# Reordering of GLU work in the convolution phase, and of the router prefix sums, embedding products and PSUM evacuations at the start of the MoE phase

A Trainium2 kernel in raw Bass, reviewed for correctness before it was run.

## The reference

~~~python
import jax, jax.numpy as jnp
from jax import lax
import numpy as np
D_MODEL = 1024
BATCH = 1
SEQ = 256
DEPTH = 2
N_MIXERS = 2
N_CONV = (DEPTH + 1) // 2
N_NSA = DEPTH // 2
CONV_WIDTH = 31
HEAD_DIM = 64
N_HEADS = D_MODEL // HEAD_DIM
N_KV = 4
GROUP = N_HEADS // N_KV
CMP_BLOCK = 32
CMP_STRIDE = 16
CMP_HIDDEN = 256
SLC_BLOCK = 64
N_SEL = 16
WINDOW = 512
Q_BLOCK = 32
ROPE_THETA = 10000.0
NSA_IN = N_HEADS * HEAD_DIM + 6 * N_KV * HEAD_DIM + 3 * N_HEADS
N_GROUPS = 4
EXPERTS_PER_GROUP = 8
N_EXPERTS = N_GROUPS * EXPERTS_PER_GROUP
EXPERT_TOPK = 2
D_EXPERT = 512
EXPERT_BLOCK = 256
PLE_DIM = 256
EPS = 1e-6
NEG = -1e30
kernel_name = "hybrid_conv_nsa_hmoe_ple"
def rms_norm(x, g):
    xf = x.astype(jnp.float32)
    y = xf * lax.rsqrt(jnp.mean(xf * xf, axis=-1, keepdims=True) + EPS)
    return (y * g.astype(jnp.float32)).astype(x.dtype)
def layer_norm(x, g, b):
    xf = x.astype(jnp.float32)
    mu = jnp.mean(xf, axis=-1, keepdims=True)
    var = jnp.mean(jnp.square(xf - mu), axis=-1, keepdims=True)
    y = (xf - mu) * lax.rsqrt(var + EPS)
    return (y * g.astype(jnp.float32) + b.astype(jnp.float32)).astype(x.dtype)
def rope(x, pos):
    half = x.shape[-1] // 2
    inv = 1.0 / (ROPE_THETA ** (jnp.arange(half, dtype=jnp.float32) / half))
    ang = pos.astype(jnp.float32)[..., None] * inv
    cos = jnp.cos(ang)[:, :, None, :]
    sin = jnp.sin(ang)[:, :, None, :]
    xf = x.astype(jnp.float32)
    x1, x2 = xf[..., :half], xf[..., half:]
    return jnp.concatenate([x1 * cos - x2 * sin, x2 * cos + x1 * sin], axis=-1).astype(x.dtype)
def masked_softmax(s, mask):
    p = jax.nn.softmax(jnp.where(mask, s, NEG), axis=-1)
    return p * mask
def conv_module(xn, w_pw1, b_pw1, w_dw, b_dw, ln_g, ln_b, w_pw2, b_pw2):
    u = xn @ w_pw1 + b_pw1
    a, g = jnp.split(u, 2, axis=-1)
    u = a * jax.nn.sigmoid(g)
    u = lax.conv_general_dilated(
        u, w_dw[:, None, :].astype(u.dtype), window_strides=(1,),
        padding=[(CONV_WIDTH - 1, 0)], dimension_numbers=("NWC", "WIO", "NWC"),
        feature_group_count=u.shape[-1]) + b_dw
    u = jax.nn.silu(layer_norm(u, ln_g, ln_b))
    return u @ w_pw2 + b_pw2
def compress(x, pe, w1, w2):
    B, T, G, dh = x.shape
    xr = x.reshape(B, T // CMP_STRIDE, CMP_STRIDE, G, dh)
    blocks = jnp.concatenate([xr[:, :-1], xr[:, 1:]], axis=2)
    blocks = blocks + pe[None, None, :, None, :]
    blocks = jnp.transpose(blocks, (0, 1, 3, 2, 4)).reshape(B, -1, G, CMP_BLOCK * dh)
    return jax.nn.gelu(blocks @ w1) @ w2
def nsa_attention(xn, positions, w_in, q_norm, k_norm, cmp_pe, cmp_w1, cmp_w2, w_out):
    B, T, _ = xn.shape
    H, G, R, dh = N_HEADS, N_KV, GROUP, HEAD_DIM
    HD, KD = H * dh, G * dh
    NC = T // CMP_STRIDE - 1
    NS = T // SLC_BLOCK
    NQ = T // Q_BLOCK
    n_sel = min(N_SEL, NS)
    a = SLC_BLOCK // CMP_STRIDE
    b = CMP_BLOCK // CMP_STRIDE
    scale = HEAD_DIM ** -0.5
    proj = xn @ w_in
    q = proj[..., :HD].reshape(B, T, H, dh)
    kv = proj[..., HD:HD + 6 * KD].reshape(B, T, 6, G, dh)
    gate = jax.nn.sigmoid(proj[..., HD + 6 * KD:].astype(jnp.float32)).reshape(B, T, G, R, 3)
    q = rope(rms_norm(q, q_norm), positions)
    k_s = rope(rms_norm(kv[:, :, 2], k_norm[1]), positions)
    k_w = rope(rms_norm(kv[:, :, 4], k_norm[2]), positions)
    kc = compress(kv[:, :, 0], cmp_pe[0], cmp_w1[0], cmp_w2[0])
    kc = rope(rms_norm(kc, k_norm[0]), positions[:, CMP_BLOCK - 1::CMP_STRIDE])
    vc = compress(kv[:, :, 1], cmp_pe[1], cmp_w1[1], cmp_w2[1])
    to_g = lambda t: jnp.moveaxis(t, 2, 1)
    kc, vc = to_g(kc), to_g(vc)
    ks_blk = to_g(k_s).reshape(B, G, NS, SLC_BLOCK, dh)
    vs_blk = to_g(kv[:, :, 3]).reshape(B, G, NS, SLC_BLOCK, dh)
    pad_w = ((0, 0), (0, 0), (WINDOW, 0), (0, 0))
    kw_pad = jnp.pad(to_g(k_w), pad_w)
    vw_pad = jnp.pad(to_g(kv[:, :, 5]), pad_w)
    q_chunks = jnp.moveaxis(jnp.transpose(q.reshape(B, T, G, R, dh), (0, 2, 3, 1, 4))
                            .reshape(B, G, R, NQ, Q_BLOCK, dh), 3, 0)
    g_chunks = jnp.moveaxis(jnp.transpose(gate, (0, 2, 3, 1, 4))
                            .reshape(B, G, R, NQ, Q_BLOCK, 3), 3, 0)
    cmp_end = CMP_STRIDE * jnp.arange(NC) + CMP_BLOCK - 1
    blk = jnp.arange(NS)
    bi = jnp.arange(B)[:, None, None, None]
    gi = jnp.arange(G)[None, :, None, None]
    def block_fn(args):
        qc, gc, c = args
        t0 = c * Q_BLOCK
        tq = t0 + jnp.arange(Q_BLOCK)
        s = jnp.einsum('bgrqd,bgkd->bgrqk', qc, kc, preferred_element_type=jnp.float32) * scale
        p_c = masked_softmax(s, cmp_end[None, :] <= tq[:, None])
        o_c = jnp.einsum('bgrqk,bgkd->bgrqd', p_c.astype(vc.dtype), vc)
        imp = p_c.sum(axis=2)
        imp = jnp.pad(imp, ((0, 0), (0, 0), (0, 0), (0, a * NS + a + b - NC)))
        p_slc = sum(imp[..., m + n: m + n + a * NS: a] for m in range(a) for n in range(b))
        cur = tq // SLC_BLOCK
        forced = (blk[None, :] == 0) | (blk[None, :] == cur[:, None]) | (blk[None, :] == cur[:, None] - 1)
        valid = blk[None, :] * SLC_BLOCK <= tq[:, None]
        score = jnp.where(forced, jnp.inf, jnp.where(valid, p_slc, -jnp.inf))
        _, idx = lax.top_k(score, n_sel)
        k_sel = ks_blk[bi, gi, idx].reshape(B, G, Q_BLOCK, n_sel * SLC_BLOCK, dh)
        v_sel = vs_blk[bi, gi, idx].reshape(B, G, Q_BLOCK, n_sel * SLC_BLOCK, dh)
        kpos = (idx[..., None] * SLC_BLOCK + jnp.arange(SLC_BLOCK)).reshape(B, G, Q_BLOCK, -1)
        mask_s = (kpos <= tq[None, None, :, None])[:, :, None]
        s = jnp.einsum('bgrqd,bgqkd->bgrqk', qc, k_sel, preferred_element_type=jnp.float32) * scale
        p_s = masked_softmax(s, mask_s)
        o_s = jnp.einsum('bgrqk,bgqkd->bgrqd', p_s.astype(v_sel.dtype), v_sel)
        kw = lax.dynamic_slice_in_dim(kw_pad, t0, WINDOW + Q_BLOCK, axis=2)
        vw = lax.dynamic_slice_in_dim(vw_pad, t0, WINDOW + Q_BLOCK, axis=2)
        kpos_w = t0 - WINDOW + jnp.arange(WINDOW + Q_BLOCK)
        mask_w = ((kpos_w[None, :] <= tq[:, None]) & (kpos_w[None, :] > tq[:, None] - WINDOW)
                  & (kpos_w[None, :] >= 0))
        s = jnp.einsum('bgrqd,bgkd->bgrqk', qc, kw, preferred_element_type=jnp.float32) * scale
        p_w = masked_softmax(s, mask_w)
        o_w = jnp.einsum('bgrqk,bgkd->bgrqd', p_w.astype(vw.dtype), vw)
        o = gc[..., 0:1] * o_c + gc[..., 1:2] * o_s + gc[..., 2:3] * o_w
        return o.astype(qc.dtype)
    out = lax.map(block_fn, (q_chunks, g_chunks, jnp.arange(NQ)))
    out = jnp.transpose(out, (1, 0, 4, 2, 3, 5)).reshape(B, T, HD)
    return out @ w_out
def hier_moe(xn, w_rg, b_rg, w_re, b_re, w_gate, w_up, w_down):
    B, T, D = xn.shape
    N = B * T
    xf = xn.reshape(N, D)
    lg = (xf @ w_rg + b_rg).astype(jnp.float32)
    pg = jax.nn.softmax(lg, axis=-1)
    pg_sel, grp = lax.top_k(pg, 1)
    le = (xf @ w_re + b_re).astype(jnp.float32).reshape(N, N_GROUPS, EXPERTS_PER_GROUP)
    le_g = jnp.take_along_axis(le, grp[:, :, None], axis=1)[:, 0]
    top_v, top_i = lax.top_k(le_g, EXPERT_TOPK)
    wts = jax.nn.softmax(top_v, axis=-1) * pg_sel
    eid = grp * EXPERTS_PER_GROUP + top_i
    A = N * EXPERT_TOPK
    e_flat = eid.reshape(A)
    tok = jnp.repeat(jnp.arange(N), EXPERT_TOPK)
    w_flat = wts.reshape(A)
    order = jnp.argsort(e_flat)
    e_s = e_flat[order]
    counts = jnp.zeros((N_EXPERTS,), jnp.int32).at[e_flat].add(1)
    pc = (counts + EXPERT_BLOCK - 1) // EXPERT_BLOCK * EXPERT_BLOCK
    ends = jnp.cumsum(pc)
    starts = jnp.cumsum(counts) - counts
    dest = (ends - pc)[e_s] + jnp.arange(A) - starts[e_s]
    n_blocks = -(-A // EXPERT_BLOCK) + N_EXPERTS
    P = n_blocks * EXPERT_BLOCK
    slot_tok = jnp.zeros((P,), jnp.int32).at[dest].set(tok[order])
    slot_w = jnp.zeros((P,), jnp.float32).at[dest].set(w_flat[order])
    blk_e = jnp.minimum(jnp.searchsorted(ends, jnp.arange(n_blocks) * EXPERT_BLOCK, side='right'),
                        N_EXPERTS - 1)
    xb = xf[slot_tok].reshape(n_blocks, EXPERT_BLOCK, D)
    def expert_block(args):
        xblk, e = args
        h = jax.nn.silu(xblk @ w_gate[e]) * (xblk @ w_up[e])
        return h @ w_down[e]
    yb = lax.map(expert_block, (xb, blk_e)).reshape(P, D)
    out = jnp.zeros((N, D), yb.dtype).at[slot_tok].add(yb * slot_w[:, None].astype(yb.dtype))
    return out.reshape(B, T, D)
def setup_inputs(seed: int = 0) -> dict:
    key = jax.random.key(seed)
    ks = iter(jax.random.split(key, 40))
    D, F = D_MODEL, D_EXPERT
    def nrm(shape, fan_in):
        return jax.random.normal(next(ks), shape, jnp.float32) * (fan_in ** -0.5)
    def gain(shape):
        return 1.0 + 0.02 * jax.random.normal(next(ks), shape, jnp.float32)
    def small(shape, s=0.02):
        return s * jax.random.normal(next(ks), shape, jnp.float32)
    x = jax.random.normal(next(ks), (BATCH, SEQ, D), jnp.float32)
    p = jax.random.normal(next(ks), (DEPTH, BATCH, SEQ, PLE_DIM), jnp.float32)
    offset = jax.random.randint(next(ks), (BATCH, 1), 0, 1024, dtype=jnp.int32)
    positions = (offset + jnp.arange(SEQ, dtype=jnp.int32)[None, :]).astype(jnp.int32)
    return {
        "x": x, "p": p, "positions": positions,
        "g_mix": gain((DEPTH, D)), "g_ffn": gain((DEPTH, D)), "g_ple": gain((DEPTH, D)),
        "conv_w_pw1": nrm((N_CONV, D, 2 * D), D), "conv_b_pw1": small((N_CONV, 2 * D)),
        "conv_w_dw": nrm((N_CONV, CONV_WIDTH, D), CONV_WIDTH), "conv_b_dw": small((N_CONV, D)),
        "conv_ln_g": gain((N_CONV, D)), "conv_ln_b": small((N_CONV, D)),
        "conv_w_pw2": nrm((N_CONV, D, D), D), "conv_b_pw2": small((N_CONV, D)),
        "nsa_w_in": nrm((N_NSA, D, NSA_IN), D),
        "nsa_q_norm": gain((N_NSA, HEAD_DIM)), "nsa_k_norm": gain((N_NSA, 3, HEAD_DIM)),
        "nsa_cmp_pe": small((N_NSA, 2, CMP_BLOCK, HEAD_DIM), 0.1),
        "nsa_cmp_w1": nrm((N_NSA, 2, CMP_BLOCK * HEAD_DIM, CMP_HIDDEN), CMP_BLOCK * HEAD_DIM),
        "nsa_cmp_w2": nrm((N_NSA, 2, CMP_HIDDEN, HEAD_DIM), CMP_HIDDEN),
        "nsa_w_out": nrm((N_NSA, N_HEADS * HEAD_DIM, D), N_HEADS * HEAD_DIM),
        "moe_w_rg": nrm((DEPTH, D, N_GROUPS), D), "moe_b_rg": small((DEPTH, N_GROUPS), 0.01),
        "moe_w_re": nrm((DEPTH, D, N_EXPERTS), D), "moe_b_re": small((DEPTH, N_EXPERTS), 0.01),
        "moe_w_gate": nrm((DEPTH, N_EXPERTS, D, F), D), "moe_w_up": nrm((DEPTH, N_EXPERTS, D, F), D),
        "moe_w_down": nrm((DEPTH, N_EXPERTS, F, D), F),
        "ple_w_proj": nrm((DEPTH, PLE_DIM, D), PLE_DIM), "ple_w_gate": nrm((DEPTH, D, D), D),
    }
def reference(x, p, positions, g_mix, g_ffn, g_ple, conv_w_pw1, conv_b_pw1, conv_w_dw, conv_b_dw,
              conv_ln_g, conv_ln_b, conv_w_pw2, conv_b_pw2, nsa_w_in, nsa_q_norm, nsa_k_norm,
              nsa_cmp_pe, nsa_cmp_w1, nsa_cmp_w2, nsa_w_out, moe_w_rg, moe_b_rg, moe_w_re, moe_b_re,
              moe_w_gate, moe_w_up, moe_w_down, ple_w_proj, ple_w_gate):
    h = x
    for i in range(DEPTH):
        xn = rms_norm(h, g_mix[i])
        j = i // N_MIXERS
        if i % N_MIXERS == 0:
            h = h + conv_module(xn, conv_w_pw1[j], conv_b_pw1[j], conv_w_dw[j], conv_b_dw[j],
                                conv_ln_g[j], conv_ln_b[j], conv_w_pw2[j], conv_b_pw2[j])
        else:
            h = h + nsa_attention(xn, positions, nsa_w_in[j], nsa_q_norm[j], nsa_k_norm[j],
                                  nsa_cmp_pe[j], nsa_cmp_w1[j], nsa_cmp_w2[j], nsa_w_out[j])
        h = h + hier_moe(rms_norm(h, g_ffn[i]), moe_w_rg[i], moe_b_rg[i], moe_w_re[i], moe_b_re[i],
                         moe_w_gate[i], moe_w_up[i], moe_w_down[i])
        gate = jax.nn.sigmoid(rms_norm(h, g_ple[i]) @ ple_w_gate[i])
        h = h + gate * (p[i] @ ple_w_proj[i])
    return h
_drawn_inputs = setup_inputs
def setup_inputs(seed=0):
    import zlib
    import numpy as np
    out = dict(_drawn_inputs(seed))
    spreads = {}
    factors = {'g_ple': 8.0, 'nsa_q_norm': 8.0, 'nsa_k_norm': 8.0, 'moe_b_rg': 2.769, 'moe_b_re': 4.107}
    for name, (base, spread) in spreads.items():
        noise = np.random.default_rng([zlib.crc32(name.encode()), seed]).standard_normal(out[name].shape)
        drawn = base * np.exp(spread * noise) if base else spread * noise
        out[name] = __import__('jax').numpy.asarray(drawn.astype(out[name].dtype))
    for name, factor in factors.items():
        out[name] = (out[name] * factor).astype(out[name].dtype)
    return out
~~~

## The kernel before

This version passed the check below.

Parts that the change does not touch are left out, as marked.

~~~python
from contextlib import ExitStack
import numpy as np
import concourse.bass as bass
from concourse import mybir
ALU = mybir.AluOpType
ACT = mybir.ActivationFunctionType
F32 = mybir.dt.float32
I32 = mybir.dt.int32
AX = mybir.AxisListType
P = 128
DEPTH = 2
D = 1024
T = 256
NT = T // P
KD = D // P
TAPS = 31
HEADS, DH, NKV = 16, 64, 4
CMP_STRIDE, CMP_BLOCK, CMP_HID = 16, 32, 256
NC_ = T // CMP_STRIDE - 1
NG, NE, NEG_E = 4, 32, 8
F = 512
SLOTS = 32
Q4 = D // 4
EPS = 1e-6
NEG = -1e30
BIGI = 1000.0
MAGIC = 12582912.0
TWO_PI = (6.28125, 1.9350051879882812e-3, 3.0199159819567e-7)
PI_LO = 3.1415925
PW1_PARTS = ((0, 1), (1, 2), (2, 4), (4, 8))
PE_TAPS, STACK = 16, 4
RUNS = PE_TAPS // STACK
DVE_TAPS = TAPS - PE_TAPS
GLU_AHEAD = 4
XW = T + STACK * (RUNS - 1)
N_VEC, N_MISC, N_ROT, N_ATT = 7, 1 + 8 + 6, 5, 3
SCALE = DH ** -0.5
ROPE_THETA = 10000.0
ACC = 0
BGU, BGX, BHT, BY = 4, 5, 6, 7
HELD = NE // 2
H_DVE = [0, 4, 6, 10, 14, 16, 20]
H_ACT = [0, 0, 2, 2, 2, 4, 4]
HN_AT = [1, 2, None, 3, 4, None]
RS_BEFORE = [0, 2, 4, 6, 9, 11]
ROW_MIX, ROW_FFN, ROW_PLE, ROW_BPW1, ROW_BDW, ROW_LNG, ROW_LNB, NROWS = 0, 16, 32, 48, 64, 72, 80, 88
def build(nc, x, p, positions, g_mix, g_ffn, g_ple, conv_w_pw1, conv_b_pw1, conv_w_dw, conv_b_dw,
          conv_ln_g, conv_ln_b, conv_w_pw2, conv_b_pw2, nsa_w_in, nsa_q_norm, nsa_k_norm,
          nsa_cmp_pe, nsa_cmp_w1, nsa_cmp_w2, nsa_w_out, moe_w_rg, moe_b_rg, moe_w_re, moe_b_re,
          moe_w_gate, moe_w_up, moe_w_down, ple_w_proj, ple_w_gate, inv_freq, out):
    with ExitStack() as ctx:
        def sb(name, shape, dt=F32):
            return ctx.enter_context(nc.sbuf_tensor(name, shape, dt))
        def sem(name):
            return ctx.enter_context(nc.semaphore(name))
        PS = ctx.enter_context(nc.psum_tensor("PS", [P, 8, 512], F32))
        ring = sb("ring", [P, 2, 12288])
        wb = sb("wb", [P, 3, 4096])
        h = sb("h", [P, NT, D])
        hn = sb("hn", [P, NT, D])
        xnT = sb("xnT", [P, KD, T])
        ppw = sb("ppw", [P, 4096])
        ident = sb("ident", [P, P])
        ones = sb("ones", [P, P])
        upper = sb("upper", [P, P])
        cmask = sb("cmask", [P, 2, P])
        vecT = sb("vecT", [P, NROWS])
        g8 = sb("g8", [P, 2, 8])
        wr = sb("wr", [P, DEPTH, KD, NG + NE])
        rowb = sb("rowb", [P, DEPTH * (NG + NE)])
        rstd = sb("rstd", [P, 2, NT])
        iot = sb("iot", [P, 32])
        ioti = sb("ioti", [P, 32], I32)
        iot256 = sb("iot256", [P, 32])
        iote = sb("iote", [P, 32])
        diot = sb("diot", [P, 32])
        thr = sb("thr", [P, 7])
        extc = sb("extc", [P, 1])
        nhalf = sb("nhalf", [P, 1])
        colp = sb("colp", [P, 1])
        stk = sb("stk", [P, 32])
        xtot = sb("xtot", [P, 1])
        tab = sb("tab", [P, 2, NE], I32)
        A = sb("arena", [P, 4400])
        off = [0]
        def carve(n):
            a = off[0]
            off[0] += n
            assert off[0] <= 4400, off[0]
            return A[:, a:a + n]
        srow = carve(512).rearrange("p (a t) -> p a t", a=2)
        wrow = carve(512).rearrange("p (a t) -> p a t", a=2)
        eqr = carve(512).rearrange("p (a t) -> p a t", a=2)
        wT = [carve(256) for _ in range(2)]
# ... lines 95 to 124 left out
        O12 = rt(128).rearrange("p (k t e) -> p k t e", k=2, t=2)
        Cc = rt(64).rearrange("p (t e) -> p t e", t=2)
        excmp = rt(8)[:, 0:7]
        sm = rt(32).rearrange("p (n t) -> p n t", t=2)
# ... lines 129 to 172 left out
        posi = sb("posi", [P, 4], I32)
        pp = ppw[:, 0:2048].rearrange("p (t d) -> p t d", t=NT)
        wproj = ppw[:, 2048:4096].rearrange("p (c d) -> p c d", c=2)
        pin = ppw[:, 0:512].rearrange("p (t d) -> p t d", t=NT)
# ... lines 177 to 183 left out
        WB = [wb[:, i, :] for i in range(3)]
        R0 = [ring[:, 0, 4096 * i:4096 * (i + 1)] for i in range(3)]
        R1 = [ring[:, 1, 4096 * i:4096 * (i + 1)] for i in range(3)]
        HX = [xnT[:, :, :].rearrange("p k q -> p (k q)"), h[:, :, :].rearrange("p t d -> p (t d)")]
# ... lines 188 to 191 left out
        S = ring[:, 1, :]
# ... lines 193 to 199 left out
        OT = S[:, 0:2048].rearrange("p (k q) -> p k q", k=8)
# ... lines 201 to 227 left out
        pw1_mm, sig_ok, glu_ok, conv_ok, lnmm, ln_c, ln_sq, ln_r, silu_ok, out_mm = [
            sem(s) for s in ("pw1_mm", "sig_ok", "glu_ok", "conv_ok", "lnmm", "ln_c", "ln_sq",
                             "ln_r", "silu_ok", "out_mm")]
        ptr, pT_ok, pp_mm, pp_ok = sem("ptr"), sem("pT_ok"), sem("pp_mm"), sem("pp_ok")
        rt_mm, rt_d, rt_e, rt_c, rt_pf, rt_s, rt_row, row_dve, row_act, tab_ok = [
            sem(s) for s in ("rt_mm", "rt_d", "rt_e", "rt_c", "rt_pf", "rt_s", "rt_row", "row_dve",
# ... lines 234 to 240 left out
        XN = ("x_sel", "x_ga", "x_xg", "x_xt", "x_xgT", "x_gu", "x_sil", "x_h", "x_ht", "x_hT", "x_y", "x_ysb", "x_done", "x_wT")
        X = {n: sem(n) for n in XN}
# ... lines 243 to 259 left out
        def _(sp):
# ... lines 261 to 276 left out
            def experts(L):
# ... lines 278 to 291 left out
                if L == 0:
                    sp.wait_ge(pp_ok, 4)
                    for i, v in enumerate((nsa_q_norm[0:1, :], nsa_k_norm[0, 1:2, :], nsa_k_norm[0, 2:3, :], nsa_k_norm[0, 0:1, :])):
                        sp.dma_start(gn[:, i, :], v.broadcast_to([P, DH])).then_inc(rot_in, 16)
# ... lines 296 to 372 left out
        def _(pe):
# ... lines 374 to 386 left out
            def xnT_ready(a, k, t):
                pe.wait_ge(xt_dve if k < 4 else xt_act, 2 * a + t + 1)
            def tokens_out(w, bank, t, done, a=None, lhs=xnT, start=True):
                for k in range(KD):
                    if a is not None:
# ... lines 392 to 395 left out
            def embeddings_T(L):
# ... lines 397 to 400 left out
                i.then_inc(ptr, 1)
            def embedding_product(L, n, t, c):
                i = pe.matmul(PS[:, 2 * n + t, :], pT2[:, c, t * P:(t + 1) * P],
                              wproj[:, c, 512 * n:512 * (n + 1)], start=(c == 0), stop=(c == 1))
                if c == 1:
                    i.then_inc(pp_mm, 1)
            def router_product(L, t):
                a = 3 * L + 1
                o = PS[:, BGU, 64 * t:64 * t + 36]
                if t == 0:
                    xnT_ready(a, 0, 0)
                    pe.matmul(o, ones[0:1, :], rowb[0:1, 36 * L:36 * (L + 1)], start=True, stop=False)
                for k in range(KD):
                    xnT_ready(a, k, t)
# ... lines 415 to 438 left out
            def pivot_sum():
                pe.wait_ge(conv_ok, 1)
                pe.matmul(PS[:, 6, T:2 * T], ones[:, :], cT[:, 0, :], start=True, stop=True).then_inc(lnmm, 1)
            for c in range(KD):
                part = (0, 1, 2, 2, 3, 3, 3, 3)[c]
# ... lines 444 to 463 left out
            pe.wait_ge(ln_acc, 2 * (KD - 3))
            pe.matmul(PS[:, 6, 0:T], ones[:, :], lsum[:, 0, :], start=True, stop=False)
            pe.matmul(PS[:, 7, 0:T], ones[:, :], lsum[:, 1, :], start=True, stop=False)
            for c in range(KD - 2, KD):
                pe.wait_ge(conv_ok, c + 1)
                i = pe.matmul(PS[:, 6, 0:T], ones[:, :], cT[:, c, :], start=False, stop=(c == KD - 1))
            i.then_inc(lnmm, 1)
            for c in range(KD - 2, KD):
                pe.wait_ge(ln_sq, c + 1)
                i = pe.matmul(PS[:, 7, 0:T], ones[:, :], sqb[c % 2], start=False, stop=(c == KD - 1))
            i.then_inc(lnmm, 1)
            for t in range(NT):
# ... lines 476 to 480 left out
                    if (t, n) == (1, 1):
                        pe.wait_ge(pT_ok, 1)
                        norm_T(1, 0)
                    for k in range(KD):
                        pe.wait_ge(silu_ok, KD * t + k + 1)
                        i = pe.matmul(PS[:, 2 * n + t, :], xnT[:, k, t * P:(t + 1) * P], dense(PW2[n])[:, k, :],
                                      start=(k == 0), stop=(k == KD - 1))
                    i.then_inc(out_mm, 1)
            def gather(lhs, between=None):
                for t in range(NT):
                    if t == 1 and between is not None:
                        between()
                    rows = hn[:, t, :].rearrange("q (p j c) -> q j p c", j=4, c=2)
                    for j in range(4):
                        i = pe.matmul(PS[32 * j:32 * j + 32, BGX, 0:Q4].rearrange("q (p c) -> q p c", c=2), lhs[:, t, :], rows[:, j],
                                      start=(t == 0), stop=(t == NT - 1))
                return i
            def xg_T():
                for c in range(2):
                    i = pe.transpose(PS[:, BGX, Q4 + P * c:Q4 + P * (c + 1)], xg[:, c::2], ident[:, :])
                return i
            def gate_up(s, xT):
                for k in range(8):
                    for j in range(4):
                        w = w_gu(s)[:, j // 2, :, :]
                        i = pe.matmul(PS[32 * j:32 * j + 32, BGU, 0:256].rearrange("q (p c) -> q p c", c=2), xT[:, k, :],
                                      w[:, k, :].rearrange("q (p h c) -> q h p c", h=2, c=2)[:, j % 2],
                                      start=(k == 0), stop=(k == 7))
                return i
            def h_T():
                pe.sem_inc(pe_step, 1)
                for c in range(2):
                    i = pe.transpose(PS[:, BHT, 64 * c:64 * (c + 1)], hh[64:128, c::2], ident[64:128, 64:128])
                return i
            def down(s):
                for q in range(4):
                    f, c = q // 2, q % 2
                    for j in range(4):
                        i = pe.matmul(PS[32 * j:32 * j + 32, BY, 0:Q4], hT[:, c, 32 * f:32 * f + 32],
                                      w_dn(s)[:, f, c, Q4 * j:Q4 * (j + 1)], start=(q == 0), stop=(q == 3))
                return i
            def scatter(w):
                for t in range(NT):
                    for j in range(4):
                        i = pe.matmul(PS[:, ACC + j, 256 * t:256 * (t + 1)], w[32 * j:32 * j + 32, t * P:(t + 1) * P],
                                      ysb[32 * j:32 * j + 32, :], start=False, stop=False, skip_group_check=True)
                return i
            def moe(L):
                a = 3 * L + 1
                pe.wait_ge(pT_ok, L + 1)
                pe.wait_ge(h_dve, H_DVE[a] - 2)
                embedding_product(L, 0, 0, 0)
                norm_T(a, 1)
                pe.wait_ge(misc_in, 16 * N_MISC)
                router_product(L, 0)
                router_product(L, 1)
                embedding_product(L, 0, 0, 1)
                for n, t in ((0, 1), (1, 0)):
                    for c in range(2):
                        embedding_product(L, n, t, c)
                embedding_product(L, 1, 1, 0)
                pe.wait_ge(const_ok, 2)
                pe.wait_ge(rt_c, 2 * L + 1)
                for t in range(NT):
                    pe.matmul(PS[:, 6, 32 * t:32 * t + 32], ones[0:1, :], iote[0:1, :], start=True, stop=False)
                    if t == 1:
                        pe.matmul(PS[:, 6, 32:64], ones[:, :], Cc[:, 0, :], start=False, stop=False)
                    i = pe.matmul(PS[:, 6, 32 * t:32 * t + 32], upper[:, :], Cc[:, t, :], start=False, stop=True)
                i.then_inc(rt_pf, 1)
                for t in range(NT):
                    i = pe.matmul(PS[0:32, 4, 256:257], Cc[:, t, :], ones[:, 0:1], start=(t == 0), stop=(t == NT - 1))
                i.then_inc(rt_pf, 1)
                def rows(v, bk):
                    for t in range(NT):
                        for s in range(2):
                            i = pe.matmul(PS[:, bk, (2 * s + t) * P:(2 * s + t + 1) * P],
                                          v[:, t, s:s + 1].broadcast_to([P, P]), ident[:, :], start=True, stop=True)
                    return i
                def extra_rounds():
                    pe.wait_ge(rt_c, 2 * L + 2)
                    pe.matmul(PS[0:1, 4, 320:352], extc[0:32, :], upper[0:32, 0:32], start=True, stop=True)
                    pe.matmul(PS[0:1, 4, 384:416], extc[0:32, :], ident[0:32, 0:32], start=True, stop=True).then_inc(rt_row, 1)
                g0 = (NE + 1) * L
                pe.wait_ge(xt_act, 2 * a + 2)
                pe.wait_ge(rt_s, 2 * L + 2)
                rows(S4, 6).then_inc(rt_row, 1)
                pe.wait_ge(hn_act, HN_AT[a])
                pe.wait_ge(sel_ok, (NE + 2) * L + 1)
                gather(sel[0], between=extra_rounds).then_inc(ga_mm, 1)
                embedding_product(L, 1, 1, 1)
                pe.wait_ge(xg_ok, g0 + 1)
                xg_T().then_inc(xt_mm, 1)
                rows(W4, 7).then_inc(rt_row, 1)
                def one_expert(it, s):
                    n = it * 2 + (s + NE * L + 1)
                    gi = it * 2 + (s + g0 + 2)
                    ld = it * 16 + 16 * (NE // 2 * L + 1)
                    e = it * 2 + s
                    pe.wait_ge(tab_ok, L + 1)
                    more = pe.value_load(tab[0:1, 0, bass.ds(e, 1)], min_val=0, max_val=7)
                    with pe.If(more > 0):
                        before = pe.value_load(tab[0:1, 1, bass.ds(e, 1)], min_val=0, max_val=64)
                        pe.wait_ge(xgT_ok, gi - 1)
                        pe.wait_ge(row_act, L + 1)
                        pe.wait_ge(row_dve, L + 1)
                        pe.wait_ge(acc_ok, 4 * (L + 1))
                        pe.sem_inc(pe_step, 1)
                        with pe.Fori(0, more) as r:
                            c = before + r + 1
                            pe.wait_ge(X["x_sel"], c)
                            gather(xsel).then_inc(X["x_ga"], 1)
                            pe.wait_ge(X["x_xg"], c)
                            xg_T().then_inc(X["x_xt"], 1)
                            pe.wait_ge(X["x_xgT"], c)
                            pe.wait_ge(gu_in[s], ld * 2)
                            gate_up(s, xxgT).then_inc(X["x_gu"], 1)
                            pe.wait_ge(X["x_h"], c)
                            h_T().then_inc(X["x_ht"], 1)
                            pe.wait_ge(X["x_hT"], c)
                            pe.wait_ge(dn_in[s], ld)
                            down(s).then_inc(X["x_y"], 1)
                            pe.wait_ge(X["x_wT"], c)
                            pe.wait_ge(X["x_ysb"], c)
                            scatter(xwT).then_inc(X["x_done"], 1)
                    pe.wait_ge(gu_in[s], ld * 2)
                    pe.wait_ge(xgT_ok, gi - 1)
                    gate_up(s, xgT).then_inc(gu_mm, 1)
                    pe.wait_ge(sel_ok, it * 2 + (s + (NE + 2) * L + 2))
                    gather(sel[1 - s]).then_inc(ga_mm, 1)
                    pe.wait_ge(row_dve, L + 1)
                    pe.wait_ge(h_ok, n)
                    h_T().then_inc(ht_mm, 1)
                    pe.wait_ge(row_act, L + 1)
                    pe.wait_ge(dn_in[s], ld)
                    pe.wait_ge(hT_ok, n)
                    down(s).then_inc(y_mm, 1)
                    pe.wait_ge(xg_ok, gi)
                    xg_T().then_inc(xt_mm, 1)
                    pe.wait_ge(wT_ok, gi - 1)
                    pe.wait_ge(y_ok, n)
                    pe.wait_ge(acc_ok, 4 * (L + 1))
                    scatter(wT[s]).then_inc(wT_free, 1)
                with pe.Fori(0, NE // 2) as it:
                    one_expert(it, 0)
# ... lines 625 to 680 left out
            def mlp_out():
# ... lines 682 to 689 left out
                for c in range(2):
                    for g in range(4):
                        for q in range(4):
                            i = pe.matmul(PS[32 * q:32 * q + NC_, 1, 256 + 64 * g:256 + 64 * g + 64], h1T[:, c, 64 + NC_ * g:64 + NC_ * (g + 1)],
                                          w2c[:, 1, c, :], start=(c == 0 and g == 0), stop=(c == 1), skip_group_check=True)
                i.then_inc(kc_mm, 1)
            def k_T(b):
# ... lines 697 to 718 left out
            def scores(hp):
# ... lines 720 to 722 left out
                for t in range(NT):
                    for i_ in range(2):
                        r = slice(64 * i_, 64 * i_ + 64)
                        i = pe.matmul(PS[:, 2 * t + i_, 0:256 * (t + 1)], qT[r, hp, t * P:(t + 1) * P],
                                      kT[r, :, g, 0:P * (t + 1)], start=True, stop=True)
                i.then_inc(s_mm, 1)
            def probs_T(hp):
# ... lines 730 to 741 left out
            def pv(hp):
# ... lines 743 to 747 left out
                for s in range(2):
                    for kb in range(2):
                        for i_ in range(2):
                            o = i_ * 768 + s * 384
                            rhs = pT[:, hp % 2, o:o + 256] if kb == 0 else pT[:, hp % 2, o + 256:o + 384]
                            pe.matmul(PS[64 * i_:64 * i_ + 64, 7, 128 * kb:256], vv[:, kb, s, 64 * g:64 * g + 64], rhs,
                                      start=(s == 0 and kb == 0), stop=False, skip_group_check=True)
                for i_ in range(2):
                    hd = 2 * hp + i_
                    r = slice(32 * (hd % 4), 32 * (hd % 4) + NC_)
                    i = pe.matmul(PS[64 * i_:64 * i_ + 64, 7, 0:256], vcr[r, g, :], PcT[r, hd // 4, :],
                                  start=False, stop=True, skip_group_check=True)
                i.then_inc(o_mm, 1)
            pe.wait_ge(kcT_ok, 2)
# ... lines 762 to 764 left out
            for hp in range(8):
                for t in range(NT):
                    i = pe.matmul(PS[:, 7, 256 * t + 32 * hp:256 * t + 32 * hp + 32], qT[:, hp, t * P:(t + 1) * P],
                                  kcB[:, hp // 2, :, :].rearrange("p u n -> p (u n)"), start=True, stop=True)
            i.then_inc(sc_mm, 1)
            scores(1)
# ... lines 771 to 796 left out
        def _(pool):
# ... lines 798 to 804 left out
            link(g.affine_select(out=ident[:, :], in_=ident[:, :], compare_op=ALU.not_equal, fill=1.0, base=0,
                                 pattern=[[-1, P]], channel_multiplier=1))
            link(g.memset(ones[:, :], 1.0))
            link(g.memset(nhalf[:, :], -0.5))
            link(g.affine_select(out=upper[:, :], in_=ones[:, :], compare_op=ALU.is_gt, fill=0.0, base=0,
                                 pattern=[[1, P]], channel_multiplier=-1))
            link(g.memset(cmask[:, :, :], 0.0))
# ... lines 812 to 882 left out
            link(g.tensor_scalar(iot256[:, :], iot[:, :], 256.0, None, ALU.add))
            link(g.tensor_scalar(iote[:, :], iot[:, :], 256.0, None, ALU.mult))
            link(g.tensor_scalar(diot[:, :], iot[:, :], -1.0, float(NE), ALU.mult, ALU.add))
            g.tensor_scalar(thr[:, :], iot[:, 1:8], float(SLOTS), None, ALU.mult).then_inc(const_ok, 1)
# ... lines 887 to 940 left out
        def _(act):
# ... lines 942 to 969 left out
            def fill2(dst, src):
                act.dma_start(dst, src, allow_slow_non_contiguous=True).then_inc(misc_in, 16)
            def router_loads(L):
                fill2(wr[:, L, :, 0:NG], moe_w_rg[L].rearrange("(k p) n -> p k n", p=P))
# ... lines 974 to 978 left out
                    fill2(posi[:, t:t + 1], positions[0:1, t * P:(t + 1) * P].rearrange("o q -> q o"))
                for g in range(NKV):
                    fill2(posi[NC_ * g:NC_ * (g + 1), 2:3],
                          positions[0:1, CMP_BLOCK - 1:T:CMP_STRIDE].rearrange("o q -> q o"))
            def squares(c):
                if c < 3:
                    act.wait_ge(ln_c, c + 1)
                else:
                    act.wait_ge(conv_ok, c + 1)
                if c >= 2:
                    act.wait_ge(ln_acc, 2 * max(c - 2, 1))
                nc.scalar.activation(sqb[c % 2], cT[:, c, :], ACT.Square).then_inc(ln_sq, 1)
            for r, v in ((ROW_MIX, g_mix), (ROW_FFN, g_ffn), (ROW_PLE, g_ple), (ROW_BPW1, conv_b_pw1),
                         (ROW_BDW, conv_b_dw), (ROW_LNG, conv_ln_g), (ROW_LNB, conv_ln_b)):
                rows = v.shape[0] * v.shape[1] // P
                act.dma_start(prow[r:r + rows, 0:P], v.rearrange("l (r c) -> (l r) c", c=P)).then_inc(vec_in, 16)
            act.dma_start(wdw_rows, conv_w_dw[0]).then_inc(wdw_in, 16)
            fill2(g8[:, :, :], g_ffn.rearrange("l (p k) -> p l k", k=8))
            norm(0, ROW_MIX)
            for c in range(KD):
                act.wait_ge(pw1_mm, c + 1)
                if c >= 2:
                    act.wait_ge(glu_ok, c - 1)
                nc.scalar.activation(sgm[c % 2], PS[:, c % 4, T:2 * T], ACT.Sigmoid,
                                     bias=vecT[:, ROW_BPW1 + 8 + c:ROW_BPW1 + 9 + c]).then_inc(sig_ok, 1)
                if c == 0:
                    act.wait_ge(vec_ok, 2)
                    for j in range(STACK):
                        for q in range(4):
                            i = nc.scalar.copy(wst[32 * j:32 * j + 32, q, :, :],
                                               wdw[32 * q:32 * q + 32, :, DVE_TAPS + j::STACK])
                    i.then_inc(xst_act, 1)
                if c >= 3:
                    squares(c - 3)
                if c >= 2:
                    act.wait_ge(tap_mm, c - 1)
                act.wait_ge(glu_ok, c + 1)
                for j in range(STACK):
                    for q in range(4):
                        i = nc.scalar.copy(xst[c % 2][32 * j:32 * j + 32, q, :],
                                           cv0[32 * q:32 * q + 32, c, DVE_TAPS + j:DVE_TAPS + j + XW])
                i.then_inc(xst_act, 1)
                if c == 5:
                    router_loads(0)
            for c in range(KD - 3, KD):
                squares(c)
            act.wait_ge(root_in, 1)
            nc.scalar.activation(var, var, ACT.Sqrt).then_inc(root_ok, 1)
            for t in range(NT):
                for c in range(KD):
                    act.wait_ge(ln_r, KD * t + c + 1)
                    q = slice(t * P, (t + 1) * P)
                    nc.scalar.activation(xnT[:, c, q], cT[:, c, q], ACT.Silu, scale=vecT[:, ROW_LNG + c:ROW_LNG + c + 1],
                                         bias=vecT[:, ROW_LNB + c:ROW_LNB + c + 1]).then_inc(silu_ok, 1)
            router_loads(1)
            position_loads()
            def moe(L):
                a = 3 * L + 1
                act.wait_ge(ptr, L + 1)
                nc.scalar.copy(pT2, PS[:, 4, :].rearrange("p (c q) -> p c q", c=2)).then_inc(pT_ok, 1)
                def products(n):
                    for t in range(NT):
                        act.wait_ge(pp_mm, 4 * L + 2 * n + t + 1)
                        nc.scalar.copy(pp[:, t, 512 * n:512 * (n + 1)], PS[:, 2 * n + t, :]).then_inc(pp_ok, 1)
                xnT_copy(a, ROW_FFN + 8 * L, 0)
                square_sum(a)
                xnT_copy(a, ROW_FFN + 8 * L, 1)
                scale_half(a)
                products(0)
                act.wait_ge(rt_d, 2 * L + 1)
                nc.scalar.activation(eg, dg, ACT.Exp).then_inc(rt_e, 1)
                act.wait_ge(rt_d, 2 * L + 2)
                nc.scalar.activation(sm[:, 4, :], sm[:, 3, :], ACT.Exp).then_inc(rt_e, 1)
                products(1)
                g0 = (NE + 1) * L
                act.wait_ge(ga_mm, g0 + 1)
                nc.scalar.copy(xg, PS[:, BGX, 0:Q4]).then_inc(xg_ok, 1)
                act.wait_ge(rt_row, 3 * L + 3)
                nc.scalar.copy(wrow, PS[:, 7, :].rearrange("p (a q) -> p a q", a=2)).then_inc(row_act, 1)
                act.wait_ge(pp_ok, 4 * (L + 1))
                for j in range(4):
                    nc.scalar.copy(PS[:, ACC + j, :].rearrange("p (t q) -> p t q", t=2),
                                   h[:, :, Q4 * j:Q4 * (j + 1)]).then_inc(acc_ok, 1)
                with act.Fori(0, NE // 2) as it:
                    for s in range(2):
                        n = it * 2 + (s + NE * L + 1)
                        gi = it * 2 + (s + g0 + 2)
                        e = it * 2 + s
                        act.wait_ge(tab_ok, L + 1)
                        more = act.value_load(tab[0:1, 0, bass.ds(e, 1)], min_val=0, max_val=7)
                        with act.If(more > 0):
                            before = act.value_load(tab[0:1, 1, bass.ds(e, 1)], min_val=0, max_val=64)
                            with act.Fori(0, more) as r:
                                c = before + r + 1
                                act.wait_ge(X["x_ga"], c)
                                nc.scalar.copy(xg, PS[:, BGX, 0:Q4]).then_inc(X["x_xg"], 1)
                                act.wait_ge(X["x_gu"], c)
                                nc.scalar.activation(gs[64:128, :], PS[0:64, BGU, 0:256], ACT.Silu).then_inc(X["x_sil"], 1)
                                act.wait_ge(X["x_y"], c)
                                nc.scalar.copy(ysb, PS[:, BY, 0:Q4]).then_inc(X["x_ysb"], 1)
                        act.wait_ge(gu_mm, n)
                        nc.scalar.activation(gs[64:128, :], PS[0:64, BGU, 0:256], ACT.Silu).then_inc(sil_ok, 1)
                        act.wait_ge(ga_mm, gi)
                        nc.scalar.copy(xg, PS[:, BGX, 0:Q4]).then_inc(xg_ok, 1)
                        act.wait_ge(y_mm, n)
                        nc.scalar.copy(ysb, PS[:, BY, 0:Q4]).then_inc(y_ok, 1)
                act.wait_ge(wT_free, NE * (L + 1) + 1)
                for j in (1, 3):
                    nc.scalar.copy(h[:, :, Q4 * j:Q4 * (j + 1)],
                                   PS[:, ACC + j, :].rearrange("p (t q) -> p t q", t=2)).then_inc(h_act, 1)
                xnT_copy(a + 1, ROW_PLE + 8 * L, 0)
                square_sum(a + 1)
                xnT_copy(a + 1, ROW_PLE + 8 * L, 1)
                if L == 0:
                    act.wait_ge(trig_ok, 1)
                    nc.scalar.activation(trig, trig, ACT.Sin).then_inc(sin_ok, 1)
                    act.wait_ge(trig_ok, 2)
                    nc.scalar.activation(tcc[0:60, 0:64], tcc[0:60, 0:64], ACT.Sin).then_inc(sin_ok, 1)
                for t in range(NT):
                    for n in range(2):
                        act.wait_ge(pl_mm, 4 * L + 2 * t + n + 1)
                        act.wait_ge(rs_ok, RS_BEFORE[a + 1] + t + 1)
                        nc.scalar.activation(hn[:, t, 512 * n:512 * (n + 1)], PS[:, 2 * n + t, :], ACT.Sigmoid,
                                             scale=rstd[:, 1, t:t + 1]).then_inc(pl_sig, 1)
                        if (t, n) == (1, 0) and L == 0:
                            xnT_copy(3, ROW_MIX + 8, 0)
            moe(0)
            square_sum(3)
            scale_half(3)
            for t in range(NT):
                for s in range(2):
                    act.wait_ge(kv_dve, 2 * t + s + 1)
                    nc.scalar.copy(vv[:, t, s, :], PS[:, 2 + 2 * s + t, 256:512]).then_inc(kv_act, 1)
                    if (t, s) == (0, 0):
                        xnT_copy(3, ROW_MIX + 8, 1)
            act.wait_ge(gate_mm, 1)
            nc.scalar.activation(gt, PS[:, 6, 0:128].rearrange("p (t c) -> p t c", t=2)[:, :, 0:48], ACT.Sigmoid).then_inc(gate_ok, 1)
            for u in range(2):
                act.wait_ge(xp_mm, u + 1)
                nc.scalar.copy(xp[:, :, :, u, :], PS[:, u, :].rearrange("p (s g e) -> p s g e", s=2, g=4)).then_inc(xp_ok, 1)
            def squares_and_root(i, t, lo, n):
                if i:
# ... lines 1121 to 1126 left out
            for t in range(NT):
                for n in range(2):
                    act.wait_ge(q_mm, 2 * t + n + 1)
                    nc.scalar.copy(raw[:, t, 8 * n:8 * n + 8, :],
                                   PS[:, 2 + 2 * n + t, :].rearrange("p (m e) -> p m e", m=8)).then_inc(c_act, 1)
                    own[0] += 1
                act.wait_ge(c_act, own[0])
                squares_and_root(2 + t, t, 0, 16)
            def kT_copy(b, n):
                act.wait_ge(qt_mm, n)
                nc.scalar.copy(kT[:, b // 2, 2 * (b % 2):2 * (b % 2) + 2, :],
                               PS[:, 6 + b % 2, :].rearrange("p (k q) -> p k q", k=2)).then_inc(qt_act, 1)
            act.wait_ge(c1_d, 1)
# ... lines 1140 to 1142 left out
            for b in range(4):
                act.wait_ge(qt_mm, 3 + b)
                nc.scalar.copy(qT[:, 2 * b:2 * b + 2, :], PS[:, 2 + b, :].rearrange("p (k q) -> p k q", k=2)).then_inc(qt_act, 1)
            act.wait_ge(c1_mm, 2)
            nc.scalar.copy(h1T, PS[:, 1, 0:256].rearrange("p (c n) -> p c n", c=2)).then_inc(c1_a, 1)
            kT_copy(2, 7)
            kT_copy(3, 8)
            act.wait_ge(kc_mm, 2)
            act.wait_ge(const_ok, 1)
            for q in range(4):
                i = nc.scalar.copy(vcr[32 * q:32 * q + NC_, :, :], PS[32 * q:32 * q + NC_, 1, 256:512].rearrange("p (g e) -> p g e", g=4))
            i.then_inc(vcr_ok, 1)
            def exps(hp):
# ... lines 1156 to 1169 left out
            act.wait_ge(sc_mm, 2)
            nc.scalar.copy(PcT[:, 0:2, :], PS[:, 4, :].rearrange("p (k q) -> p k q", k=2)).then_inc(pct_ok, 1)
            def heads_out(hp):
                act.wait_ge(o_mm, hp + 1)
                nc.scalar.copy(OT[:, hp, :], PS[:, 7, 0:256]).then_inc(o_ok, 1)
            for hp in range(8):
                if hp >= 1:
                    heads_out(hp - 1)
                for b in (1, 2):
                    act.wait_ge(t_mm, 3 * hp + b + 1)
                    nc.scalar.copy(pT[:, hp % 2, 512 * b:512 * (b + 1)], PS[:, 4 + b, :]).then_inc(pt_act, 1)
                if hp < 6:
                    exps(hp + 2)
# ... lines 1183 to 1185 left out
        def _(dve):
# ... lines 1187 to 1235 left out
            for c in range(KD):
                if c < GLU_AHEAD:
                    glu(c)
                dve.wait_ge(glu_ok, c + 1)
# ... lines 1240 to 1253 left out
                for w in range(DVE_TAPS):
# ... lines 1255 to 1265 left out
                    if w >= 1:
                        dve.wait_ge(c_dve, own[0] - 1)
                    if w == DVE_TAPS // 2 and GLU_AHEAD <= c + 1 < KD:
                        glu(c + 1)
                dve.wait_ge(c_dve, own[0])
# ... lines 1271 to 1314 left out
            def moe(L):
# ... lines 1316 to 1330 left out
                R = PS[:, BGU, 0:128].rearrange("p (t e) -> p t e", t=2)
# ... lines 1332 to 1344 left out
                first_of(lm, sm[:, 6, :], O12[:, 1], sm[:, 7, :], NE)
                v.tensor_tensor(Cc, O12[:, 0], O12[:, 1], ALU.add).then_inc(rt_c, 1)
                v.tensor_tensor(sm[:, 3, :], sm[:, 6, :], sm[:, 2, :], ALU.subtract).then_inc(rt_d, 1)
                dve.wait_ge(rt_e, 2 * L + 2)
# ... lines 1349 to 1445 left out
                for t in range(NT):
                    for n in range(2):
                        b = 2 * t + n
                        dve.wait_ge(pl_sig, 4 * L + b + 1)
                        if b == 0:
                            dve.wait_ge(pp_ok, 4 * (L + 1))
                        gsl = hn[:, t, 512 * n:512 * (n + 1)]
                        hs = h[:, t, 512 * n:512 * (n + 1)]
                        v.tensor_tensor(gsl, gsl, pp[:, t, 512 * n:512 * (n + 1)], ALU.mult).then_inc(pl_mul, 1)
                        dve.wait_ge(pl_mul, 4 * L + b + 1)
                        v.tensor_tensor(hs, hs, gsl, ALU.add).then_inc(h_dve, 1)
# ... lines 1457 to 1653 left out
_INS = ['x', 'p', 'positions', 'g_mix', 'g_ffn', 'g_ple', 'conv_w_pw1', 'conv_b_pw1', 'conv_w_dw', 'conv_b_dw',
# ... lines 1655 to 1657 left out
def kernel(**inputs):
# ... lines 1659 to 1661 left out
    from concourse.bass_utils import run_bass_kernel_spmd as _run
    nc = _bacc.Bacc("TRN2", target_bir_lowering=False, num_devices=1)
    arrays, args = {}, []
    given = {name: _np.ascontiguousarray(inputs[name]) for name in _INS}
    half = DH // 2
    given["inv_freq"] = (1.0 / (ROPE_THETA ** (_np.arange(half, dtype=_np.float32) / half))).astype(_np.float32)[None, :]
    for name, a in given.items():
        arrays[f"in_{name}"] = a
        args.append(nc.dram_tensor(f"in_{name}", a.shape, _mybir.dt.from_np(a.dtype), kind="ExternalInput").ap())
    args.append(nc.dram_tensor("out_h", (1, T, D), F32, kind="ExternalOutput").ap())
# ... lines 1672 to 1674 left out
~~~

## The change

The version shortens waits at two phase starts. In the convolution loop, every GLU except the last now runs at the head of its own chunk. In the MoE prologue, the two constant matmuls that seed the slot prefix with `iote` are issued before the router's one-hot counts arrive, and half of one embedding product fills a later PE gap. ACT now interleaves its four product copies with the router exponentials and the first gather copy.

~~~diff
--- before.py
+++ after.py
@@ -30,9 +30,9 @@
 PW1_PARTS = ((0, 1), (1, 2), (2, 4), (4, 8))
 PE_TAPS, STACK = 16, 4
 RUNS = PE_TAPS // STACK
 DVE_TAPS = TAPS - PE_TAPS
-GLU_AHEAD = 4
+GLU_AHEAD = KD - 1
 XW = T + STACK * (RUNS - 1)
 N_VEC, N_MISC, N_ROT, N_ATT = 7, 1 + 8 + 6, 5, 3
 SCALE = DH ** -0.5
 ROPE_THETA = 10000.0
@@ -537,16 +537,16 @@
                 embedding_product(L, 0, 0, 1)
                 for n, t in ((0, 1), (1, 0)):
                     for c in range(2):
                         embedding_product(L, n, t, c)
-                embedding_product(L, 1, 1, 0)
                 pe.wait_ge(const_ok, 2)
+                for t in range(NT):
+                    pe.matmul(PS[:, 6, 32 * t:32 * t + 32], ones[0:1, :], iote[0:1, :], start=True, stop=False, skip_group_check=True)
                 pe.wait_ge(rt_c, 2 * L + 1)
                 for t in range(NT):
-                    pe.matmul(PS[:, 6, 32 * t:32 * t + 32], ones[0:1, :], iote[0:1, :], start=True, stop=False)
                     if t == 1:
-                        pe.matmul(PS[:, 6, 32:64], ones[:, :], Cc[:, 0, :], start=False, stop=False)
-                    i = pe.matmul(PS[:, 6, 32 * t:32 * t + 32], upper[:, :], Cc[:, t, :], start=False, stop=True)
+                        pe.matmul(PS[:, 6, 32:64], ones[:, :], Cc[:, 0, :], start=False, stop=False, skip_group_check=True)
+                    i = pe.matmul(PS[:, 6, 32 * t:32 * t + 32], upper[:, :], Cc[:, t, :], start=False, stop=True, skip_group_check=True)
                 i.then_inc(rt_pf, 1)
                 for t in range(NT):
                     i = pe.matmul(PS[0:32, 4, 256:257], Cc[:, t, :], ones[:, 0:1], start=(t == 0), stop=(t == NT - 1))
                 i.then_inc(rt_pf, 1)
@@ -560,8 +560,9 @@
                     pe.wait_ge(rt_c, 2 * L + 2)
                     pe.matmul(PS[0:1, 4, 320:352], extc[0:32, :], upper[0:32, 0:32], start=True, stop=True)
                     pe.matmul(PS[0:1, 4, 384:416], extc[0:32, :], ident[0:32, 0:32], start=True, stop=True).then_inc(rt_row, 1)
                 g0 = (NE + 1) * L
+                embedding_product(L, 1, 1, 0)
                 pe.wait_ge(xt_act, 2 * a + 2)
                 pe.wait_ge(rt_s, 2 * L + 2)
                 rows(S4, 6).then_inc(rt_row, 1)
                 pe.wait_ge(hn_act, HN_AT[a])
@@ -1035,25 +1036,26 @@
             def moe(L):
                 a = 3 * L + 1
                 act.wait_ge(ptr, L + 1)
                 nc.scalar.copy(pT2, PS[:, 4, :].rearrange("p (c q) -> p c q", c=2)).then_inc(pT_ok, 1)
-                def products(n):
-                    for t in range(NT):
-                        act.wait_ge(pp_mm, 4 * L + 2 * n + t + 1)
-                        nc.scalar.copy(pp[:, t, 512 * n:512 * (n + 1)], PS[:, 2 * n + t, :]).then_inc(pp_ok, 1)
+                def product(n, t):
+                    act.wait_ge(pp_mm, 4 * L + 2 * n + t + 1)
+                    nc.scalar.copy(pp[:, t, 512 * n:512 * (n + 1)], PS[:, 2 * n + t, :]).then_inc(pp_ok, 1)
                 xnT_copy(a, ROW_FFN + 8 * L, 0)
                 square_sum(a)
                 xnT_copy(a, ROW_FFN + 8 * L, 1)
                 scale_half(a)
-                products(0)
+                product(0, 0)
                 act.wait_ge(rt_d, 2 * L + 1)
                 nc.scalar.activation(eg, dg, ACT.Exp).then_inc(rt_e, 1)
+                product(0, 1)
+                product(1, 0)
                 act.wait_ge(rt_d, 2 * L + 2)
                 nc.scalar.activation(sm[:, 4, :], sm[:, 3, :], ACT.Exp).then_inc(rt_e, 1)
-                products(1)
                 g0 = (NE + 1) * L
                 act.wait_ge(ga_mm, g0 + 1)
                 nc.scalar.copy(xg, PS[:, BGX, 0:Q4]).then_inc(xg_ok, 1)
+                product(1, 1)
                 act.wait_ge(rt_row, 3 * L + 3)
                 nc.scalar.copy(wrow, PS[:, 7, :].rearrange("p (a q) -> p a q", a=2)).then_inc(row_act, 1)
                 act.wait_ge(pp_ok, 4 * (L + 1))
                 for j in range(4):
~~~

## The check

The check is the build for the chip, then a run in the instruction-level simulator with its race detector on. The run must end, and the outputs must be finite and agree with the reference within bounds. The ways it can end:

A. it passes
B. a data race: two accesses to the same memory (SBUF, PSUM or DRAM) that nothing orders, a PSUM bank conflict among them
C. a semaphore race: a wait that different increments can meet, or an increment or clear that is not ordered with a wait and can change what the wait sees
D. deadlock or hang: instructions wait on each other for ever, whether the build finds the cycle, the simulator stops, or the run times out
E. NaN or inf turns up in an output or on the way
F. wrong values: finite, but they differ from the reference by more than the check allows
G. a read of memory that was never written or still holds another tile's data, or an access out of bounds
H. the build refuses the kernel: no space, an operand or instruction that the hardware rules do not allow, or a check of the builder such as low-precision accumulation
I. the chip stops the program with an error

## The review, before the run

**Slot prefix in PSUM bank 6 (least trust).** The old order for each `t` was the `iote` seed with `start=True`, then the accumulations up to `stop=True`. Group 0 was finished before group 1 opened.

The new order issues both seeds first: `for t in range(NT): pe.matmul(PS[:, 6, 32 * t:32 * t + 32], ones[0:1, :], iote[0:1, :], start=True, ...)`. Both groups are then open in one bank and the same four quadrants, because M is 128.

The Trainium skill's "PSUM — Partial Sum Buffer" page says a starting matmul clears the written-bits of the whole 2 KiB bank over the quadrants it writes. It clears the bits and leaves the data.

Traced in order:
- Seed t=0: columns 0:32 hold 256·e and their bits are set.
- Seed t=1: every bit in the bank is cleared, then only 32:64 are set. Columns 0:32 still hold 256·e, with clear bits.
- `upper` × `Cc[:, 0, :]`, `start=False`: the bits at 0:32 are clear, so it overwrites. The result is the rank alone.
- `ones` × `Cc[:, 0, :]` and `upper` × `Cc[:, 1, :]` on 32:64: the bits are set, so both add. This half is right.

A token of the first half in expert 5 with rank 3 should get 1283 and gets 3. All first-half assignments then carry small numbers belonging to expert 0's range. Expert 0 gathers sums of unrelated tokens, and the other experts lose their first-half tokens. This happens in both layers.

`skip_group_check=True`, new on these matmuls, silences the check on open groups without changing the bits. The kernel itself depends on bank-wide clearing. `mlp_out` uses `start=(c == 0 and g == 0)`, so g = 1..3 must find clear bits. The old version passed with that.

The damage stays finite. Ranks feed comparisons, not addresses. The trip counts in `tab` appear to come from the separate count matmul `PS[0:32, 4, 256:257]`, which is intact. Empty slots give zeros. No hang, NaN or out-of-bounds access should follow.

**Bank 6 issued before `rt_c`.** `router_product(L, 0)` and `(L, 1)` call `xnT_ready` for every k, so both evacuators have passed the transposes before the seeds. `const_ok` still precedes the read of `iote`. `Cc` is still read only after `rt_c`. No race was found.

**Embedding product (1,1).** The c=0 half moves after the prefix matmuls, and c=1 still follows the first gather. Bank 3 has no other user between them, and `pp_mm` still counts (0,0), (0,1), (1,0), (1,1).

**ACT order.** `product(0,1)` and `product(1,0)` wait for `pp_mm` 4L+2 and 4L+3, which PE raises before its `rt_c` wait. `product(1,1)` now follows the `xg` copy. PE raises `ga_mm`, then `pp_mm` 4L+4, and only then waits on `xg_ok`, so no cycle forms. `pp_ok` still rises four per layer, and the `acc_ok` copies still wait for `4 * (L + 1)`.

**GLU_AHEAD = 7.** Chunks 0..6 call `glu(c)` at their head, and chunk 6 calls `glu(7)` at w=7, so each runs exactly once. `dve.wait_ge(glu_ok, c + 1)` still guards the taps. `sgm[c % 2]` is still protected by ACT's `glu_ok, c - 1`. The sigmoid for chunk c follows ACT iteration c-1, whose visible needs concern earlier chunks. Chunks 4 to 6 take the form that chunks 0 to 3 already had. The hidden PE tap order leaves a little doubt about a stall.

**Shapes and numerics.** No shape, dtype or allocation changes. Reordering the copies does not change their values.

Chances: A 5, B 3, C 1, D 2, E 1, F 85, G 1, H 2, I 0.
Forecast: F.

## The result

The version gave wrong values.

~~~text
output 0 (1, 256, 1024): relative error 9.157e+00 (under 2e-2 is asked for); farthest at (0, 0, 689): -158.8032684326172 for -0.09722106903791428
~~~

## The repair

A later version passed the same check. Against the failing version:

~~~diff
--- before.py
+++ after.py
@@ -534,24 +534,24 @@
                 pe.wait_ge(misc_in, 16 * N_MISC)
                 router_product(L, 0)
                 router_product(L, 1)
                 embedding_product(L, 0, 0, 1)
                 for n, t in ((0, 1), (1, 0)):
                     for c in range(2):
                         embedding_product(L, n, t, c)
                 pe.wait_ge(const_ok, 2)
                 for t in range(NT):
-                    pe.matmul(PS[:, 6, 32 * t:32 * t + 32], ones[0:1, :], iote[0:1, :], start=True, stop=False, skip_group_check=True)
-                pe.wait_ge(rt_c, 2 * L + 1)
-                for t in range(NT):
+                    pe.matmul(PS[:, 6, 32 * t:32 * t + 32], ones[0:1, :], iote[0:1, :], start=True, stop=False)
+                    if t == 0:
+                        pe.wait_ge(rt_c, 2 * L + 1)
                     if t == 1:
-                        pe.matmul(PS[:, 6, 32:64], ones[:, :], Cc[:, 0, :], start=False, stop=False, skip_group_check=True)
-                    i = pe.matmul(PS[:, 6, 32 * t:32 * t + 32], upper[:, :], Cc[:, t, :], start=False, stop=True, skip_group_check=True)
+                        pe.matmul(PS[:, 6, 32:64], ones[:, :], Cc[:, 0, :], start=False, stop=False)
+                    i = pe.matmul(PS[:, 6, 32 * t:32 * t + 32], upper[:, :], Cc[:, t, :], start=False, stop=True)
                 i.then_inc(rt_pf, 1)
                 for t in range(NT):
                     i = pe.matmul(PS[0:32, 4, 256:257], Cc[:, t, :], ones[:, 0:1], start=(t == 0), stop=(t == NT - 1))
                 i.then_inc(rt_pf, 1)
                 def rows(v, bk):
                     for t in range(NT):
                         for s in range(2):
                             i = pe.matmul(PS[:, bk, (2 * s + t) * P:(2 * s + t + 1) * P],
                                           v[:, t, s:s + 1].broadcast_to([P, P]), ident[:, :], start=True, stop=True)
~~~

## Why

**Fault.** The slot prefix builds two accumulation groups in PSUM bank 6: columns 0:32 for t=0 and 32:64 for t=1. Each output covers all 128 partitions, so both groups lie in the same four quadrants.

The failing version opens both groups before it adds anything:

`for t in range(NT): pe.matmul(PS[:, 6, 32 * t:32 * t + 32], ones[0:1, :], iote[0:1, :], start=True, stop=False, skip_group_check=True)`

The Trainium skill's "PSUM — Partial Sum Buffer" page says that a starting matmul clears the written-bits of the whole 2 KiB bank in the quadrants it writes, and leaves the data. It then sets the bits of its own columns only. PE therefore runs this sequence:

1. Seed t=0 writes 256·e into columns 0:32 and sets their bits.
2. Seed t=1 clears every bit of the bank, writes 256·e into 32:64 and sets the bits of 32:64. Columns 0:32 keep their data with clear bits.
3. `upper` × `Cc[:, 0, :]` with `start=False` meets clear bits at 0:32. It overwrites the seed, and only the rank within the expert is left.
4. The two matmuls onto 32:64 meet set bits and add correctly.

For rank 3 in expert 5 the first half holds 3 where 5·256 + 3 = 1283 belongs. First-half assignments of different experts that share a rank now share one number, and that number lies in the range of expert 0. Tokens should then be combined and routed wrongly; the selection code that uses these numbers is left out above.

The tool reports finite values with a relative error of 9.157. Its farthest element is at token 0, which belongs to the first half. This agrees with the trace but does not prove it, since one position is little evidence.

**Repair.** Both seeds return to the loop that completes each group. The t=1 seed is now issued after the `stop=True` matmul of t=0. It still clears the bits of 0:32, but nothing accumulates there any more, so the finished sums stay. This reordering is the cure.

`if t == 0: pe.wait_ge(rt_c, 2 * L + 1)` keeps the first seed ahead of the wait, so part of the intended overlap survives. The wait comes before the prefix matmuls' reads of `Cc` in both versions and is not part of the fault.

By the same rule, removing `skip_group_check=True` alone would not repair the numbers. The flag is also on `scatter`, `pv` and `mlp_out` in versions that passed. The groups no longer interleave, so these matmuls no longer need it.

**Lines with nothing to do with it.** `GLU_AHEAD = KD - 1`, the later `embedding_product(L, 1, 1, 0)` and the split of `products(n)` into `product(n, t)` are not in the repair's diff. They remain in the version that passed.

**Another cure, not run.** Both seeds could stay early if only the t=0 seed had `start=True`. The t=1 seed with `start=False` would find bits already cleared by the first and would overwrite.

**Not settled.** No run separates the reordering from the removed flags, and no intermediate value of bank 6 is shown. The exact size of the error depends on the selection code, which is left out above.

## On a chip

Yes, the chip would give wrong numbers and no error. The Trainium skill's "PSUM — Partial Sum Buffer" page reports as measured on trn2 that, with two groups open in one bank and quadrant, the second group's starting matmul clears the first group's bits, after which the first group's next matmul overwrites its partial sum. Applying it here takes `start=True` to be the flag for the first matmul of a group.

## The review in hindsight

The review chose F and named the cause that the repair removes. The deciding step was tracing the bits and the data of bank 6 separately, matmul by matmul, instead of treating columns 0:32 and 32:64 as independent because they do not overlap. It also looked for the same rule elsewhere in the kernel: the loop of `mlp_out` that is shown starts only with `start=(c == 0 and g == 0)`, so its later column groups rely on the bits that the first start cleared. Reading `skip_group_check=True` as a change that leaves the bits alone fits the result too.

Its clearance of the other edits held: the GLU schedule, the moved embedding product and the ACT copies all stay in the passing version.

One weakness is that the consequences after the prefix are stated more firmly than the shown code allows. "Ranks feed comparisons, not addresses" and "Empty slots give zeros" rest on lines left out above. The finite result agrees with them but does not show them.

## What to carry to other kernels

When accumulating matmuls are reordered, list for each PSUM bank and quadrant which groups are open, and trace the written-bits apart from the data. A later `start=True` clears the bits of the whole bank in its quadrants, so an open group in other columns loses its partial sum at its next matmul. Finish one group before starting the next, or start only on the first matmul into each bank and quadrant and let the later groups, on disjoint columns not written since that start, find clear bits. A newly added `skip_group_check=True` is a reason to make this trace by hand.
